# A change to a kernel

A Trainium2 kernel in raw Bass. Each change is traced through the code before it is run; then its result is given, and at the end why.

## The inputs

From the reference program:

~~~python
D_MODEL = 1024
BATCH = 1
SEQ = 128
DEPTH = 2
DEC_BATCH = 1
DEC_SEQ = 256
PAST_LEN = 128
GRID_W = 64
HEAD_DIM = 64
ATT_DIM = D_MODEL // 2
RWKV_DIM = D_MODEL // 4
CONV_DIM = D_MODEL // 4
MIX_DIM = ATT_DIM + RWKV_DIM + CONV_DIM
ATT_HEADS = ATT_DIM // HEAD_DIM
ATT_KV_HEADS = 2
ATT_GROUP = ATT_HEADS // ATT_KV_HEADS
KV_DIM = ATT_KV_HEADS * HEAD_DIM
WINDOW = 128
ATT_BLOCK = 128
ROPE_THETA = 10000.0
RWKV_HEADS = RWKV_DIM // HEAD_DIM
W_RANK = 32
A_RANK = 32
G_RANK = 64
RWKV_LNX_EPS = 64e-5
CONV_WIDTH = 3
CONV_GROUPS = CONV_DIM // HEAD_DIM
PEER_HEADS = 8
PEER_NKEYS = 128
PEER_EXPERTS = PEER_NKEYS * PEER_NKEYS
PEER_TOPK = 16
PEER_DKEY = 256
PEER_HALF = PEER_DKEY // 2
PEER_CHUNK = 128
LN_EPS = 1e-5
ALPHA = (2 * DEPTH) ** 0.25
BETA = (8 * DEPTH) ** -0.25
NEG = -1e30
IN_WIDTHS = (ATT_DIM, KV_DIM, KV_DIM,
             RWKV_DIM, RWKV_DIM, RWKV_DIM, 2 * W_RANK, 2 * A_RANK, G_RANK,
             CONV_DIM, CONV_DIM, CONV_DIM)
~~~

The reference program's inputs, by name, type and shape:

~~~text
x_prompt: float32 [1, 128, 1024]
x_sample: float32 [1, 256, 1024]
cache_k: float32 [1, 2, 128, 2, 64]
cache_v: float32 [1, 2, 128, 2, 64]
state_rwkv: float32 [1, 2, 2, 4, 64, 64]
c: float32 [1, 1024]
c_ctx: float32 [1024]
ln_in_g: float32 [1024]
ln_in_b: float32 [1024]
w_ada: float32 [2, 1024, 6144]
b_ada: float32 [2, 6144]
w_in: float32 [2, 1024, 2496]
w_out: float32 [2, 1024, 1024]
att_sink: float32 [2, 8]
rw_w0: float32 [2, 2, 256]
rw_w_up: float32 [2, 2, 32, 256]
rw_a0: float32 [2, 2, 256]
rw_a_up: float32 [2, 2, 32, 256]
rw_g_up: float32 [2, 64, 256]
rw_kk: float32 [2, 256]
rw_ka: float32 [2, 256]
rw_rk: float32 [2, 256]
rw_lnx_g: float32 [2, 256]
rw_lnx_b: float32 [2, 256]
conv_w: float32 [2, 3, 256]
ln1_g: float32 [2, 1024]
ln1_b: float32 [2, 1024]
ln2_g: float32 [2, 1024]
ln2_b: float32 [2, 1024]
peer_wq: float32 [2, 1024, 2048]
peer_subkeys: float32 [2, 8, 2, 128, 128]
peer_u: float32 [2, 16384, 1024]
peer_v: float32 [2, 16384, 1024]
~~~

## The kernel

This version passes the check below. Parts that the changes do not touch are left out, as marked.

~~~python
import numpy as np
import concourse.bass as bass
from concourse import mybir
from concourse.alu_op_type import AluOpType as ALU
from contextlib import ExitStack
ACT = mybir.ActivationFunctionType
AX = mybir.AxisListType
F32, F32R, BF16, U32 = mybir.dt.float32, mybir.dt.float32r, mybir.dt.bfloat16, mybir.dt.uint32
P = 128
D = 1024
KD = D // P
DEPTH = 2
TILES = 3
TOK = TILES * P
SEQ_OF_TILE = (0, 1, 1)
HD = 64
RANK = 32
CHUNK = 64
# ... lines 19 to 24 left out
ALPHA = (2 * DEPTH) ** 0.25
TOPK = 16
NK = 128
PH = 8
JG = 32
JSTEP = TOK * 1 // JG
# ... lines 31 to 40 stand in the diff
def filled(n):
    return 16 * (n // SLOTS + 1)
class Turns:
    def __init__(self, names, banks):
        self.n = {name: i for i, name in enumerate(names)}
        self.banks = banks
    def at(self, *name):
        i = self.n[name]
        return i % self.banks, i // self.banks
def layer_row(ap, l):
    row = ap[bass.ds(l, 1)]
    names = " ".join(f"x{i}" for i in range(len(ap.shape) - 1))
    first, rest = names.split(" ", 1) if " " in names else (names, "")
    return row.rearrange(f"a {names} -> (a {first}) {rest}")
def norm_steps(nc, dve, link, x, stats, mv, rstd, var_ready, std_ready, count, g, b, out):
    for h in range(2):
        ins = nc.vector.bn_stats(stats[:, 6 * h:6 * h + 6], x[:, 512 * h:512 * h + 512])
    link(ins)
    link(nc.vector.bn_aggr(mv, stats))
    nc.vector.tensor_scalar(mv[:, 1:2], mv[:, 1:2], LN_EPS, None, ALU.add).then_inc(var_ready, 1)
    dve.wait_ge(std_ready, count)
    link(nc.vector.reciprocal(rstd, rstd))
    link(nc.vector.tensor_scalar(out, x, mv[:, 0:1], rstd, ALU.subtract, ALU.mult))
    link(nc.vector.tensor_tensor(out, out, g, ALU.mult))
    return nc.vector.tensor_tensor(out, out, b, ALU.add)
def clear(nc, sems):
    for s in sems:
        nc.sync.sem_clear(s)
    nc.all_engine_barrier()
class Core:
    pass
def make_core(nc, ctx, dram):
    c = Core()
    c.nc, c.dram = nc, dram
    sb = lambda name, shape, dt=F32: ctx.enter_context(nc.sbuf_tensor(name, shape, dt))
    sem = lambda name: ctx.enter_context(nc.semaphore(name))
    c.ring = sb("ring", [P, SLOTS, PIECE])
    c.ident = sb("ident", [P, P])
# ... lines 79 to 221 stand in the diff
    count = [0]
    def link(ins):
        count[0] += 1
        ins.then_inc(done, 1)
        eng.wait_ge(done, count[0])
    return link
def project(c, l, pT):
# ... lines 229 to 236 stand in the diff
            def _(sp):
                for n in range(AT_IN + SLOTS, AT_OUT + SLOTS):
                    b, r = at("proj", 2 * (n - SLOTS - AT_IN) + 1)
                    sp.wait_ge(full[b], r + 1)
                    fill_slot(c, sp, l, n)
# ... lines 242 to 248 stand in the diff
                    nc.scalar.copy(pT[:, n, :], bank[b][:, 0:TOK]).then_inc(free[b], 1)
            @block.vector
            def _(dve):
                modulate(c, s, dve, 0, hT)
                for n in range(1, N_IN, 2):
                    b, r = at("proj", n)
                    dve.wait_ge(full[b], r + 1)
# ... lines 256 to 263 stand in the diff
                        pe.wait_ge(free[b], r + 1)
                for n in range(N_IN):
                    b, r = at("proj", n)
                    m = AT_IN + n // 2
                    pe.wait_ge(c.ring_full[slot(m)], filled(m))
                    pe.wait_ge(free[b], r)
                    w = c.ring[:, slot(m), :].rearrange("p (h k n) -> p h k n", h=2, k=KD)
                    for k in range(KD):
                        ins = nc.tensor.matmul(bank[b][:, 0:TOK], w[:, n % 2, k, :], hT[:, k, :],
# ... lines 273 to 280 stand in the diff
            for k in range(4):
                f = 4 * h + k
                ins = c.nc.tensor.transpose(s.bank[b][:, k * P:(k + 1) * P], x[:, t, f * P:(f + 1) * P], c.ident[:, :])
            ins.then_inc(s.full[b], 1)
# ... lines 285 to 295 left out
def attention(c, l, pT, mixT):
    nc, dram = c.nc, c.dram
    turns = [("rot", b) for b in range(5)] + [("avT",)]
# ... lines 299 to 303 left out
    with ExitStack() as ctx:
        s = Stage(c, ctx, "att", turns, ["tables_in", "k_out", "k_stored", "vdone", "pdone", "adone", "maxed", "expd",
                                         "sums", "scaled", "att_done", "conv_cols", "sink_exp"])
        at, bank, full, free, S = s.steps.at, s.bank, s.full, s.free, s.named
# ... lines 308 to 322 left out
        with nc.Block() as block:
            @block.sync
            def _(sp):
                for dst, src in ((cosT, dram["cosT"]), (sinT, dram["sinT"]), (rotate, dram["rotate"])):
                    sp.dma_start(dst[:, :], src).then_inc(S["tables_in"], 16)
                sp.dma_start(mask[:, :, :], dram["att_mask"]).then_inc(S["tables_in"], 16)
                sp.dma_start(sink[:, :], layer_row(dram["sink"], l)).then_inc(S["tables_in"], 16)
                sp.dma_start(conv_w[:, :, :], layer_row(dram["conv_w"], l)).then_inc(S["tables_in"], 16)
                sp.dma_start(cacheT[:, :], layer_row(dram["cache_kT"], l)).then_inc(S["tables_in"], 16)
                sp.dma_start(vkey[:, 0, :], layer_row(dram["cache_v"], l)).then_inc(S["tables_in"], 16)
                sp.dma_start(layer_row(dram["new_k"], l), pT[:, KB, 0:P]).then_inc(S["k_stored"], 16)
                sp.dma_start(layer_row(dram["new_v"], l), pT[:, VB, 0:P]).then_inc(S["k_stored"], 16)
                sp.wait_ge(S["k_stored"], 32)
            @block.gpsimd
            def _(pool):
# ... lines 338 to 352 left out
            def _(act):
                b, r = at("avT")
                act.wait_ge(full[b], r + 1)
                nc.scalar.copy(vkey[:, 1:4, :], bank[b][:, 0:TOK].rearrange("p (t n) -> p t n", t=TILES)).then_inc(free[b], 1)
                for t in range(TILES):
                    nk = 1 if t == 0 else 3
                    act.wait_ge(S["maxed"], t + 1)
                    for h in range(HEADS):
                        nc.scalar.activation(prob[:, t % 2, h, 0:nk * P], prob[:, t % 2, h, 0:nk * P], ACT.Exp,
                                             bias=row[:, t, 1, h:h + 1], accum_out=row[:, t, 2, h:h + 1])
                    nc.scalar.activation(row[:, t, 3, :], row[:, t, 3, :], ACT.Exp).then_inc(S["expd"], 1)
# ... lines 364 to 374 left out
            def _(dve):
# ... lines 376 to 386 left out
                for t in range(TILES):
# ... lines 388 to 414 left out
                    for bb in range(4):
                        b, r = at("att", t, bb)
                        dve.wait_ge(full[b], r + 1)
                        nc.vector.tensor_copy(mixT[:, bb, t * P:(t + 1) * P], bank[b][:, 0:P]).then_inc(free[b], 1)
# ... lines 419 to 467 left out
def rwkv(c, l, pT, mixT):
    nc, dram = c.nc, c.dram
    turns = [("decay", d, g) for d in range(2) for g in range(2)]
# ... lines 471 to 490 left out
    with ExitStack() as ctx:
# ... lines 492 to 494 left out
        at, bank, full, free, S = s.steps.at, s.bank, s.full, s.free, s.named
        cols, one_ka = s.sb("cols", [P, N_COLS]), s.sb("one_ka", [P, 2])
# ... lines 497 to 500 left out
        gate, kk, kdsum, y = (s.sb(n, [P, 2, TOK]) for n in ("gate", "kk", "kdsum", "y"))
# ... lines 502 to 529 left out
            def _(sp):
                sp.wait_ge(S["zeroed"], 1)
                for d in range(2):
                    for h in range(4):
                        rows = slice(HD * (h % 2), HD * (h % 2) + HD)
                        sp.dma_start(s_init[rows, d, h // 2, rows],
                                     dram["state_T"][bass.ds(l, 1), d, h].rearrange("a p n -> (a p) n")).then_inc(S["states_in"], 16)
                for d in range(2):
                    sp.wait_ge(S["state_out"], 2 * (d + 1))
                    for h in range(4):
                        rows = slice(HD * (h % 2), HD * (h % 2) + HD)
                        sp.dma_start(dram["new_state_T"][bass.ds(l, 1), d, h].rearrange("a p n -> (a p) n"),
                                     state_at(h // 2, 0, 2)[rows, rows]).then_inc(S["states"], 16)
                    sp.wait_ge(S["states"], 64 * (d + 1))
            @block.gpsimd
            def _(pool):
                nc.gpsimd.memset(s_init[:, :, :, :], 0.0).then_inc(S["zeroed"], 1)
                nc.gpsimd.memset(BK_tok[:, :, :, :, :, :], 0.0).then_inc(S["zeroed"], 1)
# ... lines 548 to 929 left out
        clear(nc, s.sems)
def output(c, l, mixT):
    nc, dram = c.nc, c.dram
    turns = [("out", n, t) for n in range(N_POUT) for t in range(TILES)]
    NW = PIECE // KD
    with ExitStack() as ctx:
        s = Stage(c, ctx, "output", turns, ["x_in", "vdone", "var_ready", "std_ready", "normed", "stored"])
        at, bank, full, free, S = s.steps.at, s.bank, s.full, s.free, s.named
        x, part, gates, gb = s.sb("x", [P, TILES, D]), s.sb("part", [P, TILES, D]), s.sb("gates", [P, 2, D]), s.sb("gb", [P, 2, D])
        stats, mv, rstd = s.sb("stats", [P, TILES, 12]), s.sb("mv", [P, TILES, 2]), s.sb("rstd", [P, TILES])
        with nc.Block() as block:
            @block.sync
            def _(sp):
                for n in range(AT_OUT + SLOTS, AT_Q + SLOTS):
                    b, r = at("out", n - SLOTS - AT_OUT, TILES - 1)
                    sp.wait_ge(full[b], r + 1)
                    fill_slot(c, sp, l, n)
            @block.scalar
            def _(act):
                load_for_norm(c, l, act, S["x_in"], x, gates, 0, gb, "ln1")
                for t in range(TILES):
                    act.wait_ge(S["var_ready"], t + 1)
                    nc.scalar.activation(rstd[:, t:t + 1], mv[:, t, 1:2], ACT.Sqrt).then_inc(S["std_ready"], 1)
                for t in range(TILES):
                    act.wait_ge(S["normed"], t + 1)
                    act.dma_start(c.x_dram[t], x[:, t, :]).then_inc(S["stored"], 16)
                act.wait_ge(S["stored"], 16 * TILES)
            @block.vector
            def _(dve):
                link = in_order(dve, S["vdone"])
                dve.wait_ge(S["x_in"], 16 * LOADS_FOR_NORM)
                for n in range(N_POUT):
                    for t in range(TILES):
                        b, r = at("out", n, t)
                        cols = slice(n * NW, (n + 1) * NW)
                        dve.wait_ge(full[b], r + 1)
                        nc.vector.tensor_tensor(part[:, t, cols], bank[b][:, 0:NW], gates[:, SEQ_OF_TILE[t], cols], ALU.mult).then_inc(free[b], 1)
# ... lines 967 to 970 left out
                for t in range(TILES):
                    link(nc.vector.scalar_tensor_tensor(x[:, t, :], x[:, t, :], ALPHA, part[:, t, :], ALU.mult, ALU.add))
                    norm_steps(nc, dve, link, x[:, t, :], stats[:, t, :], mv[:, t, :], rstd[:, t:t + 1], S["var_ready"],
                               S["std_ready"], t + 1, gb[:, 0, :], gb[:, 1, :], x[:, t, :]).then_inc(S["normed"], 1)
            @block.tensor
            def _(pe):
                for n in range(N_POUT):
                    m = AT_OUT + n
                    pe.wait_ge(c.ring_full[slot(m)], filled(m))
                    w = c.ring[:, slot(m), :].rearrange("p (k n) -> p k n", k=KD)
                    for t in range(TILES):
                        b, r = at("out", n, t)
                        pe.wait_ge(free[b], r)
                        for k in range(KD):
                            ins = nc.tensor.matmul(bank[b][:, 0:NW], mixT[:, k, t * P:(t + 1) * P], w[:, k, :],
                                                   start=(k == 0), stop=(k == KD - 1))
                        ins.then_inc(full[b], 1)
        clear(nc, s.sems)
LOADS_FOR_NORM = TILES + 4
def load_for_norm(c, l, eng, loaded, x, gates, which, gb, name):
# ... lines 991 to 1007 stand in the diff
        cand = s.sb("cand", [P, PH, TOPK * TOPK])
        best, pos = s.sb("best", [P, PH, TOPK]), s.sb("pos", [P, PH, TOPK], U32)
        half, halff = s.sb("half", [P, 2, PH * TOPK], U32), s.sb("halff", [P, 2, PH * TOPK])
# ... lines 1011 to 1013 left out
        rows = s.sb("rows", [P, 2, PH])
        rest = s.sb("rest", [P, TOK])
        gT = s.sb("gT", [P, TOK])
        with nc.Block() as block:
# ... lines 1018 to 1030 stand in the diff
                    b, r = at("q", n)
                    act.wait_ge(full[b], r + 1)
                    nc.scalar.copy(qT[:, n, :], bank[b][:, 0:TOK]).then_inc(free[b], 1)
                for t in range(TILES):
                    for n in range(HP // 4):
                        b, r = at("sc", t, n)
# ... lines 1037 to 1044 stand in the diff
                V = nc.vector
                modulate(c, s, dve, 1, hT)
                for t in range(TILES):
                    for h in range(2):
# ... lines 1049 to 1052 left out
                dve.wait_ge(S["keys_in"], 32)
                for t in range(TILES):
# ... lines 1055 to 1070 left out
                    for h in range(PH):
                        first = top[:, 2 * h, :].unsqueeze(2).to_broadcast([P, TOPK, TOPK])
# ... lines 1073 to 1093 left out
                    for w in range(2):
                        place = halff[:, w, :].unsqueeze(2).to_broadcast([P, PH * TOPK, TOPK])
# ... lines 1096 to 1104 left out
                    V.tensor_tensor(c3, best[:, :, :], best[:, :, 0:1].to_broadcast([P, PH, TOPK]),
                                    ALU.subtract).then_inc(S["exp_asked"], 1)
                    dve.wait_ge(S["exps"], t + 1)
                    link(V.tensor_reduce(rows[:, 0, :], c3, AX.X, ALU.add))
                    link(V.reciprocal(rows[:, 1, :], rows[:, 0, :]))
                    V.tensor_tensor(c3, c3, rows[:, 1, :].unsqueeze(2).to_broadcast([P, PH, TOPK]), ALU.mult).then_inc(S["routed"], 1)
                for t in range(TILES):
                    b, r = at("route", t)
                    dve.wait_ge(full[b], r + 1)
                    cols = slice(t * P, (t + 1) * P)
                    V.tensor_copy(route[:, 0:2, cols], bank[b][:, 0:2 * P].rearrange("p (w n) -> p w n", w=2))
                    link(V.tensor_copy(gT[:, cols], bank[b][:, 2 * P:3 * P]))
                link(V.tensor_copy(route[:, 2, :], gT[:, :]))
# ... lines 1118 to 1127 stand in the diff
                        pe.wait_ge(free[b], r + 1)
                for n in range(HP):
                    b, r = at("q", n)
                    m = AT_Q + n // 2
                    pe.wait_ge(c.ring_full[slot(m)], filled(m))
# ... lines 1133 to 1138 left out
                pe.wait_ge(S["keys_in"], 32)
# ... lines 1140 to 1142 left out
                for t in range(TILES):
                    for n in range(HP // 4):
                        b, r = at("sc", t, n)
                        pe.wait_ge(free[b], r)
                        for i in range(4):
# ... lines 1148 to 1160 stand in the diff
    STEPS = NK
    BT = TOK // JG
    UN = 4
    with ExitStack() as ctx:
        sem = lambda name: ctx.enter_context(nc.semaphore("exp_" + name))
        sb = lambda name, shape, dt=F32: ctx.enter_context(nc.sbuf_tensor("exp_" + name, shape, dt))
# ... lines 1167 to 1174 left out
        iota_in, zeroed = sem("iota_in"), sem("zeroed")
        u_hi, u_lo, v_hi, v_lo = sem("u_hi"), sem("u_lo"), sem("v_hi"), sem("v_lo")
        act_done, acc_done, w_done = sem("act_done"), sem("acc_done"), sem("w_done")
        gelu_done, wa_done, wa_hi, wa_lo = sem("gelu_done"), sem("wa_done"), sem("wa_hi"), sem("wa_lo")
        ai_ready, bj_hot, bj_ready, w_stored = sem("ai_ready"), sem("bj_hot"), sem("bj_ready"), sem("w_stored")
        sems = [iota_in, zeroed, u_hi, u_lo, v_hi, v_lo, act_done, acc_done, w_done, gelu_done, wa_done, wa_hi, wa_lo,
# ... lines 1181 to 1197 left out
        with nc.Block() as block:
            @block.sync
            def _(sp):
                sp.dma_start(iota[:, :], dram["iota"]).then_inc(iota_in, 16)
                with sp.Fori(1, STEPS // UN) as it:
                    for q in range(4):
                        steps_split = it * UN - UN + 2 * (q // 2 + 1)
                        if q % 2 == 0:
                            sp.wait_ge(u_lo, steps_split)
                        else:
                            sp.wait_ge(v_lo, steps_split * 2 + 1)
                        src = dram["uv"[q % 2]][bass.ds(l, 1), bass.ds(it * 2 + q // 2, 1)]
                        sp.dma_start(c.ring[:, at_slot(q), :], src.rearrange("a b p n -> (a b p) n")).then_inc(c.ring_full[at_slot(q)], 16)
            @block.gpsimd
            def _(pool):
# ... lines 1213 to 1225 left out
                def step(it, it8, chunk, u, j, last):
# ... lines 1227 to 1229 left out
                    for h in range(2):
                        cols = slice(512 * h, 512 * h + 512)
# ... lines 1232 to 1236 left out
            def _(act):
                def step(it, it8, chunk, u, j, last):
# ... lines 1239 to 1242 left out
                    nc.scalar.copy(was[:, u % 2, 0, :], wa[:, :]).then_inc(wa_hi, 1)
                    q = V_PIECE[u // 2]
                    act.wait_ge(c.ring_full[at_slot(q)], have(q, it))
                    for h in range(2):
                        cols = slice(512 * h, 512 * h + 512)
                        act.wait_ge(acc_done, 2 * j + (h + 2))
                        nc.scalar.copy(Vs[:, 0, cols], part_of(q, u)[:, cols]).then_inc(v_hi, 1)
# ... lines 1250 to 1252 left out
            def _(dve):
# ... lines 1254 to 1277 left out
                def split_u(it, u, j):
                    q = U_PIECE[u // 2]
                    dve.wait_ge(c.ring_full[at_slot(q)], have(q, it))
                    dve.wait_ge(act_done, j + 1)
                    V.tensor_copy(Us[:, u % 2, 0, :], part_of(q, u)).then_inc(u_hi, 1)
# ... lines 1283 to 1285 left out
                def step(it, it8, chunk, u, j, last):
# ... lines 1287 to 1293 left out
                    V.tensor_tensor(was[:, u % 2, 1, :], wa[:, :], was[:, u % 2, 0, :].bitcast(F32), ALU.subtract).then_inc(wa_lo, 1)
# ... lines 1295 to 1301 left out
            def _(pe):
# ... lines 1303 to 1312 left out
                def add_v(buf, first=False, last=False):
                    for h in range(2):
                        cols = slice(512 * h, 512 * h + 512)
# ... lines 1316 to 1340 left out
                    add_v((u + 1) % 2)
                    if chunk < CHUNKS - 1:
                        build_w(j + JG, u)
                main_loop(pe, step)
# ... lines 1345 to 1351 stand in the diff
        sem = lambda name: ctx.enter_context(nc.semaphore("fin_" + name))
        sb = lambda name, shape, dt=F32: ctx.enter_context(nc.sbuf_tensor("fin_" + name, shape, dt))
        x, part, gates, gb = sb("x", [P, TILES, D]), sb("part", [P, TILES, D]), sb("gates", [P, 2, D]), sb("gb", [P, 2, D])
        stats, mv, rstd = sb("stats", [P, TILES, 12]), sb("mv", [P, TILES, 2]), sb("rstd", [P, TILES])
        x_in, vdone, var_ready, std_ready, normed, stored = map(sem, ("x_in", "vdone", "var_ready", "std_ready", "normed", "stored"))
        with nc.Block() as block:
            @block.scalar
            def _(act):
                load_for_norm(c, l, act, x_in, x, gates, 1, gb, "ln2")
                for t in range(TILES):
                    act.wait_ge(var_ready, t + 1)
# ... lines 1363 to 1368 stand in the diff
                    sp.dma_start(dram["y"][t], x[:, t, :]).then_inc(stored, 16)
                sp.wait_ge(stored, 32 * TILES)
            @block.vector
            def _(dve):
                link = in_order(dve, vdone)
                dve.wait_ge(x_in, 16 * LOADS_FOR_NORM)
                for t in range(TILES):
                    for h in range(2):
                        cols = slice(512 * h, 512 * h + 512)
                        ins = nc.vector.tensor_tensor(part[:, t, cols], acc[2 * t + h][:, :], gates[:, SEQ_OF_TILE[t], cols], ALU.mult)
                    link(ins)
# ... lines 1380 to 1392 stand in the diff
                project(c, l, pT)
                attention(c, l, pT, mixT)
                rwkv(c, l, pT, mixT)
                output(c, l, mixT)
            with ExitStack() as mid:
                xs = mid.enter_context(nc.sbuf_tensor("xs", [P, 2, KD, TOK], F32R))
                route = mid.enter_context(nc.sbuf_tensor("route", [P, 5, TOK], BF16))
# ... lines 1400 to 1403 left out
def shape_constants():
# ... lines 1405 to 1410 left out
    for axis, pos in enumerate((t // HD, t % HD)):
# ... lines 1412 to 1416 left out
        for axis in range(2):
# ... lines 1418 to 1428 left out
        before = (s_ < t_) if d == 0 else (s_ > t_)
# ... lines 1430 to 1435 left out
    return {
        "ident": np.eye(P, dtype=f), "cosT": np.tile(cosT, (2, 1)), "sinT": np.tile(sinT, (2, 1)), "rotate": rot,
        "att_mask": mask, "gram_mask": gram.reshape(P, 2, 4 * P), "level_mask": level,
        "headones": (s_ // HD == t_ // HD).astype(f), "resets": resets,
        "iota16": np.tile(np.arange(TOPK, dtype=f), (P, 1)),
    }
def lay_out(i):
# ... lines 1443 to 1451 left out
    order = np.concatenate([np.r_[b * HD:(b + 1) * HD, (4 + b) * HD:(5 + b) * HD] for b in range(4)])
    w_in = cat([i["w_in"][:, :, order], i["w_in"][:, :, 512:]], axis=2)
    starts = [0, 128, 256, 384, 512, 640, 768, 896, 1024, 1152, 1280, 1408, 1536, 1664, 1728, 1856, 1984, 2112, 2240, 2368]
    w_in = cat([w_in[:, :, a:a + P] for a in starts], axis=2)
    w_out = cat([i["w_out"][:, order, :], i["w_out"][:, 512:, :]], axis=1)
    out = {
# ... lines 1458 to 1464 stand in the diff
        "v": tile(i["peer_v"].reshape(L, P, NK // 2, 2 * D).transpose(0, 2, 1, 3)),
        "cache_kT": tile(i["cache_k"][0].reshape(L, P, P).transpose(0, 2, 1)),
        "cache_v": i["cache_v"][0].reshape(L, P, P),
        "sink": np.repeat(i["att_sink"][:, None, :], P, axis=1),
# ... lines 1469 to 1487 left out
    dram = {k: nc.dram_tensor("in_" + k, v.shape, mybir.dt.from_np(v.dtype), kind="ExternalInput").ap() for k, v in arrays.items()}
# ... lines 1489 to 1495 left out
~~~

## The check

Each version is built for the chip and then run in the instruction-level simulator with its race detector on. The run must end, and the outputs must be finite and agree with the reference within bounds. A version can fail by a data race, a semaphore race, a deadlock, NaN or inf, wrong values, a read of memory that it has not written, or a refusal by the build. The simulator fills memory that was never written with NaN and refuses most reads of bytes that still belong to an earlier tile. The race detector takes semaphore waits and drains, with what follows from them, as order. Queue order serves between TensorE's matmuls and transposes, except in the row-tile case below; on another engine it does not order a compute instruction's write after an earlier compute instruction's read, whatever the distance. It also counts as data races, when nothing orders them, two engines on one PSUM bank and 32-partition quadrant, reads included; two matmuls from different row tiles of one tiling mode into one bank and quadrant; and two Pool instructions in which different Q7 cores both read or both write the same 16 partitions, the cores being counted from each operand's start partition. A wait on an engine's compute instruction covers its earlier compute instructions. Most reads of SBUF or PSUM bytes last written under another tensor's name are refused, padding included.

## Change 1, to the kernel above

~~~diff
--- before.py
+++ after.py
@@ -31,10 +31,14 @@
 SLOTS = 4
 PIECE = 2048
 N_ADA, N_PIN, N_POUT, N_PQ, N_PEXP = 24, 10, 4, 8, 128
-AT_IN = N_ADA
+AT_IN = 0
 AT_OUT = AT_IN + N_PIN
 AT_Q = AT_OUT + N_POUT
-AT_EXP = AT_Q + N_PQ
+AT_ADA = AT_Q + N_PQ
+AT_EXP = AT_ADA + N_ADA
+NW_ADA = PIECE // KD
+NEXT = DEPTH - 1
+assert DEPTH == 2
 C_W0, C_A0, C_KK, C_KA, C_RK, C_LG, C_LB, C_CW, N_COLS = 0, 4, 8, 10, 12, 14, 16, 18, 24
 def slot(n):
     return n % SLOTS
@@ -79,143 +83,137 @@
     c.mod_cols = sb("mod_cols", [P, 4, KD, 2])
     c.ring_full = [sem(f"ring_full{i}") for i in range(SLOTS)]
     c.x_dram = nc.dram_tensor("x_between_blocks", [TILES, P, D], F32, kind="Internal").ap()
-    c.gate_dram = nc.dram_tensor("gate_rows", [2, 2, D], F32, kind="Internal").ap()
+    c.gate_dram = nc.dram_tensor("gate_rows", [DEPTH + 1, 2, 2, D], F32, kind="Internal").ap()
+    c.silu, c.ones = sb("cond_silu", [P, KD, 2]), sb("ones", [1, 2])
     return c
 def piece_source(c, l, n):
-    for first, name in ((AT_EXP, "u"), (AT_Q, "wq"), (AT_OUT, "w_out"), (AT_IN, "w_in"), (0, "w_ada")):
+    for first, name in ((AT_EXP, "u"), (AT_ADA, "w_ada"), (AT_Q, "wq"), (AT_OUT, "w_out"), (AT_IN, "w_in")):
         if n >= first:
             break
     m = n - first
+    if name == "w_ada":
+        return c.dram[name][NEXT, m]
     if name == "u":
         name, m = ("u", "v")[m % 2], m // 2
     return c.dram[name][bass.ds(l, 1), m].rearrange("a p n -> (a p) n")
 def fill_slot(c, sp, l, n):
     sp.dma_start(c.ring[:, slot(n), :], piece_source(c, l, n)).then_inc(c.ring_full[slot(n)], 16)
-def input_norm(c):
+def ada_product(c, s, pe, rows, piece_full, count, ring_slot, n):
+    b, r = s.steps.at("ada", n)
+    pe.wait_ge(piece_full, count)
+    pe.wait_ge(s.free[b], r)
+    out, w = s.bank[b][0:2, 0:NW_ADA], c.ring[:, ring_slot, :].rearrange("p (k n) -> p k n", k=KD)
+    c.nc.tensor.matmul(out, c.ones[:, :], rows[0:1, n * NW_ADA:(n + 1) * NW_ADA], start=True, stop=False)
+    for k in range(KD):
+        ins = c.nc.tensor.matmul(out, c.silu[:, k, :], w[:, k, :], start=False, stop=(k == KD - 1))
+    ins.then_inc(s.full[b], 1)
+def ada_copy(c, s, act, rows, n):
+    b, r = s.steps.at("ada", n)
+    act.wait_ge(s.full[b], r + 1)
+    c.nc.scalar.copy(rows[:, n * NW_ADA:(n + 1) * NW_ADA], s.bank[b][0:2, 0:NW_ADA]).then_inc(s.free[b], 1)
+def ada_transposes(c, s, pe, rows):
+    b, r = s.steps.at("cols")
+    for n in range(N_ADA):
+        bb, rr = s.steps.at("ada", n)
+        pe.wait_ge(s.free[bb], rr + 1)
+    pe.wait_ge(s.free[b], r)
+    for i, q in enumerate((0, 1, 3, 4)):
+        for k in range(KD):
+            ins = c.nc.tensor.transpose(s.bank[b][:, 2 * (i * KD + k):2 * (i * KD + k) + 2],
+                                        rows[:, q * D + k * P:q * D + (k + 1) * P], c.ident[0:2, 0:2])
+    ins.then_inc(s.full[b], 1)
+def ada_columns(c, s, dve):
+    b, r = s.steps.at("cols")
+    dve.wait_ge(s.full[b], r + 1)
+    cols = s.bank[b][:, 0:64].rearrange("p (q k s) -> p q k s", q=4, k=KD)
+    c.nc.vector.tensor_copy(c.mod_cols[:, 0::2], cols[:, 0::2])
+    c.nc.vector.tensor_scalar(c.mod_cols[:, 1::2], cols[:, 1::2], 1.0, None, ALU.add).then_inc(s.free[b], 1)
+def store_gates(c, s, act, rows, place, stored):
+    for n in range(N_ADA):
+        b, r = s.steps.at("ada", n)
+        act.wait_ge(s.free[b], r + 1)
+    for i, q in enumerate((2, 5)):
+        act.dma_start(place[i], rows[:, q * D:(q + 1) * D]).then_inc(stored, 16)
+    act.wait_ge(stored, 32)
+def begin(c):
     nc, dram = c.nc, c.dram
     with ExitStack() as ctx:
-        sb = lambda name, shape, dt=F32: ctx.enter_context(nc.sbuf_tensor(name, shape, dt))
-        sem = lambda name: ctx.enter_context(nc.semaphore(name))
-        x = sb("in_x", [P, TILES, D])
-        gb = sb("in_gb", [P, 2, D])
-        stats, mv, rstd = sb("in_stats", [P, TILES, 12]), sb("in_mv", [P, TILES, 2]), sb("in_rstd", [P, TILES])
-        loaded, var_ready, std_ready, normed, stored, vdone = map(
-            sem, ("in_loaded", "in_var_ready", "in_std_ready", "in_normed", "in_stored", "in_vdone"))
+        s = Stage(c, ctx, "begin", [("ada", n) for n in range(N_ADA)] + [("cols",)],
+                  ["x_in", "gb_in", "cond_in", "bias_in", "var_ready", "std_ready", "normed", "stored", "vdone",
+                   "exp_ready", "cond_ready", "gates_stored"])
+        S = s.named
+        piece_full = [s.sem(f"piece_full{i}") for i in range(SLOTS)]
+        x, gb, rows = s.sb("x", [P, TILES, D]), s.sb("gb", [P, 2, D]), s.sb("rows", [2, 6 * D])
+        stats, mv, rstd = s.sb("stats", [P, TILES, 12]), s.sb("mv", [P, TILES, 2]), s.sb("rstd", [P, TILES])
+        cond, cexp = s.sb("cond", [P, KD, 2]), s.sb("cond_exp", [P, KD, 2])
         with nc.Block() as block:
             @block.sync
             def _(sp):
-                sp.dma_start(c.ident[:, :], dram["ident"]).then_inc(loaded, 16)
-                for t in range(TILES):
-                    sp.dma_start(x[:, t, :], dram["x_in"][t]).then_inc(loaded, 16)
-                for i in range(2):
-                    sp.dma_start(gb[:, i, :], dram["ln_in"][i].partition_broadcast(P)).then_inc(loaded, 16)
-                for t in range(TILES):
-                    sp.wait_ge(normed, t + 1)
-                    sp.dma_start(c.x_dram[t], x[:, t, :]).then_inc(stored, 16)
-                sp.wait_ge(stored, 16 * TILES)
+                sp.dma_start(cond[:, :, :], dram["cond"]).then_inc(S["cond_in"], 16)
+                sp.dma_start(rows[0:1, :], dram["b_ada"][0:1]).then_inc(S["bias_in"], 16)
+                for n in range(N_ADA + SLOTS):
+                    if n >= SLOTS:
+                        b, r = s.steps.at("ada", n - SLOTS)
+                        sp.wait_ge(s.full[b], r + 1)
+                    if n < N_ADA:
+                        sp.dma_start(c.ring[:, slot(n), :], dram["w_ada"][0, n]).then_inc(piece_full[slot(n)], 16)
+                    else:
+                        fill_slot(c, sp, 0, n - N_ADA)
             @block.scalar
             def _(act):
-                for t in range(TILES):
-                    act.wait_ge(var_ready, t + 1)
-                    nc.scalar.activation(rstd[:, t:t + 1], mv[:, t, 1:2], ACT.Sqrt).then_inc(std_ready, 1)
+                act.dma_start(c.ident[:, :], dram["ident"]).then_inc(S["gb_in"], 16)
+                for t in range(TILES):
+                    act.dma_start(x[:, t, :], dram["x_in"][t]).then_inc(S["x_in"], 16)
+                for i in range(2):
+                    act.dma_start(gb[:, i, :], dram["ln_in"][i].partition_broadcast(P)).then_inc(S["gb_in"], 16)
+                act.wait_ge(S["cond_in"], 16)
+                nc.scalar.activation(cexp[:, :, :], cond[:, :, :], ACT.Exp, scale=-1.0).then_inc(S["exp_ready"], 1)
+                for t in range(TILES):
+                    act.wait_ge(S["var_ready"], t + 1)
+                    nc.scalar.activation(rstd[:, t:t + 1], mv[:, t, 1:2], ACT.Sqrt).then_inc(S["std_ready"], 1)
+                    ada_copy(c, s, act, rows, t)
+                for n in range(TILES, N_ADA):
+                    ada_copy(c, s, act, rows, n)
+                for t in range(TILES):
+                    act.wait_ge(S["normed"], t + 1)
+                    act.dma_start(c.x_dram[t], x[:, t, :]).then_inc(S["stored"], 16)
+                store_gates(c, s, act, rows, c.gate_dram[0], S["gates_stored"])
+                act.wait_ge(S["stored"], 16 * TILES)
             @block.vector
             def _(dve):
-                count = [0]
-                def link(ins):
-                    count[0] += 1
-                    ins.then_inc(vdone, 1)
-                    dve.wait_ge(vdone, count[0])
-                dve.wait_ge(loaded, 16 * (TILES + 3))
-                for t in range(TILES):
-                    norm_steps(nc, dve, link, x[:, t, :], stats[:, t, :], mv[:, t, :], rstd[:, t:t + 1],
-                               var_ready, std_ready, t + 1, gb[:, 0, :], gb[:, 1, :], x[:, t, :]).then_inc(normed, 1)
-        clear(nc, [loaded, var_ready, std_ready, normed, stored, vdone])
-def modulation(c, l):
-    nc, dram = c.nc, c.dram
-    steps = Turns([("ada", n) for n in range(N_ADA)] + [("cols",)], 8)
-    NW = PIECE // KD
-    with ExitStack() as ctx:
-        sb = lambda name, shape, dt=F32: ctx.enter_context(nc.sbuf_tensor(name, shape, dt))
-        sem = lambda name: ctx.enter_context(nc.semaphore(name))
-        cond, cexp, silu = sb("cond", [P, KD, 2]), sb("cond_exp", [P, KD, 2]), sb("cond_silu", [P, KD, 2])
-        bias = sb("ada_bias", [2, 6 * D])
-        mod = sb("mod_rows", [2, 6 * D])
-        bank = [ctx.enter_context(nc.psum_tensor(f"mod_bank{i}", [P, 512], F32)) for i in range(8)]
-        full = [sem(f"mod_full{i}") for i in range(8)]
-        free = [sem(f"mod_free{i}") for i in range(8)]
-        loaded, exp_ready, vdone, gates_stored = map(sem, ("mod_loaded", "mod_exp", "mod_vdone", "gates_stored"))
-        cond_ready, gates_ready = sem("cond_ready"), sem("gates_ready")
-        sems = full + free + [loaded, exp_ready, vdone, gates_stored, cond_ready, gates_ready]
-        with nc.Block() as block:
-            @block.sync
-            def _(sp):
-                for n in range(AT_IN + SLOTS):
-                    if n >= SLOTS:
-                        b, r = steps.at("ada", n - SLOTS)
-                        sp.wait_ge(full[b], r + 1)
-                    fill_slot(c, sp, l, n)
-            @block.scalar
-            def _(act):
-                act.dma_start(cond[:, :, :], dram["cond"]).then_inc(loaded, 16)
-                act.dma_start(bias[:, :], layer_row(dram["b_ada"], l)).then_inc(loaded, 16)
-                act.wait_ge(loaded, 32)
-                nc.scalar.activation(cexp[:, :, :], cond[:, :, :], ACT.Exp, scale=-1.0).then_inc(exp_ready, 1)
-                act.wait_ge(gates_ready, 1)
-                for i, q in enumerate((2, 5)):
-                    act.dma_start(c.gate_dram[i], mod[:, q * D:(q + 1) * D]).then_inc(gates_stored, 16)
-                act.wait_ge(gates_stored, 32)
-            @block.vector
-            def _(dve):
-                dve.wait_ge(exp_ready, 1)
-                nc.vector.tensor_scalar(cexp[:, :, :], cexp[:, :, :], 1.0, None, ALU.add).then_inc(vdone, 1)
-                dve.wait_ge(vdone, 1)
-                nc.vector.reciprocal(cexp[:, :, :], cexp[:, :, :]).then_inc(vdone, 1)
-                dve.wait_ge(vdone, 2)
-                nc.vector.tensor_tensor(silu[:, :, :], cond[:, :, :], cexp[:, :, :], ALU.mult).then_inc(cond_ready, 1)
-                for n in range(N_ADA):
-                    b, r = steps.at("ada", n)
-                    dve.wait_ge(full[b], r + 1)
-                    ins = nc.vector.tensor_tensor(mod[:, n * NW:(n + 1) * NW], bank[b][0:2, 0:NW],
-                                                  bias[:, n * NW:(n + 1) * NW], ALU.add)
-                    ins.then_inc(free[b], 1)
-                b, r = steps.at("cols")
-                dve.wait_ge(full[b], r + 1)
-                cols = bank[b][:, 0:64].rearrange("p (q k s) -> p q k s", q=4, k=KD)
-                nc.vector.tensor_copy(c.mod_cols[:, 0::2], cols[:, 0::2])
-                nc.vector.tensor_scalar(c.mod_cols[:, 1::2], cols[:, 1::2], 1.0, None, ALU.add).then_inc(gates_ready, 1)
+                link = in_order(dve, S["vdone"])
+                nc.vector.memset(c.ones[:, :], 1.0)
+                dve.wait_ge(S["exp_ready"], 1)
+                link(nc.vector.tensor_scalar(cexp[:, :, :], cexp[:, :, :], 1.0, None, ALU.add))
+                link(nc.vector.reciprocal(cexp[:, :, :], cexp[:, :, :]))
+                nc.vector.tensor_tensor(c.silu[:, :, :], cond[:, :, :], cexp[:, :, :], ALU.mult).then_inc(S["cond_ready"], 1)
+                dve.wait_ge(S["x_in"], 16 * TILES)
+                dve.wait_ge(S["gb_in"], 16 * 3)
+                for t in range(TILES):
+                    norm_steps(nc, dve, link, x[:, t, :], stats[:, t, :], mv[:, t, :], rstd[:, t:t + 1], S["var_ready"],
+                               S["std_ready"], t + 1, gb[:, 0, :], gb[:, 1, :], x[:, t, :]).then_inc(S["normed"], 1)
+                ada_columns(c, s, dve)
             @block.tensor
             def _(pe):
-                pe.wait_ge(cond_ready, 1)
+                pe.wait_ge(S["cond_ready"], 1)
+                pe.wait_ge(S["bias_in"], 16)
                 for n in range(N_ADA):
-                    b, r = steps.at("ada", n)
-                    pe.wait_ge(c.ring_full[slot(n)], filled(n))
-                    pe.wait_ge(free[b], r)
-                    w = c.ring[:, slot(n), :].rearrange("p (k n) -> p k n", k=KD)
-                    for k in range(KD):
-                        ins = nc.tensor.matmul(bank[b][0:2, 0:NW], silu[:, k, :], w[:, k, :],
-                                               start=(k == 0), stop=(k == KD - 1))
-                    ins.then_inc(full[b], 1)
-                b, r = steps.at("cols")
-                for n in range(N_ADA - 8, N_ADA):
-                    bb, rr = steps.at("ada", n)
-                    pe.wait_ge(free[bb], rr + 1)
-                for i, q in enumerate((0, 1, 3, 4)):
-                    for k in range(KD):
-                        ins = nc.tensor.transpose(bank[b][:, 2 * (i * KD + k):2 * (i * KD + k) + 2],
-                                                  mod[:, q * D + k * P:q * D + (k + 1) * P], c.ident[0:2, 0:2])
-                ins.then_inc(full[b], 1)
-        clear(nc, sems)
+                    ada_product(c, s, pe, rows, piece_full[slot(n)], filled(n), slot(n), n)
+                pe.wait_ge(S["gb_in"], 16 * 3)
+                ada_transposes(c, s, pe, rows)
+        clear(nc, s.sems)
 class Stage:
     def __init__(self, c, ctx, name, turns, semaphores, banks=8):
         self.nc, self.ctx, self.name = c.nc, ctx, name
         self.steps = Turns(turns, banks)
         self.bank = [ctx.enter_context(c.nc.psum_tensor(f"{name}_bank{i}", [P, 512], F32)) for i in range(banks)]
+        self.sems = []
         self.full = [self.sem(f"full{i}") for i in range(banks)]
         self.free = [self.sem(f"free{i}") for i in range(banks)]
         self.named = {n: self.sem(n) for n in semaphores}
-        self.sems = self.full + self.free + list(self.named.values())
     def sem(self, name):
-        return self.ctx.enter_context(self.nc.semaphore(f"{self.name}_{name}"))
+        self.sems.append(self.ctx.enter_context(self.nc.semaphore(f"{self.name}_{name}")))
+        return self.sems[-1]
     def sb(self, name, shape, dt=F32):
         return self.ctx.enter_context(self.nc.sbuf_tensor(f"{self.name}_{name}", shape, dt))
 def in_order(eng, done):
@@ -229,8 +227,9 @@
     nc, dram = c.nc, c.dram
     turns = [("xT", t, h) for t in range(TILES) for h in range(2)] + [("proj", b) for b in range(N_IN)]
     with ExitStack() as ctx:
-        s = Stage(c, ctx, "project", turns, ["x_in"])
-        at, bank, full, free, x_in = s.steps.at, s.bank, s.full, s.free, s.named["x_in"]
+        s = Stage(c, ctx, "project", turns, [])
+        at, bank, full, free = s.steps.at, s.bank, s.full, s.free
+        x_in = [s.sem(f"x_in{t}") for t in range(TILES)]
         x, hT = s.sb("x", [P, TILES, D]), s.sb("hT", [P, KD, TOK])
         with nc.Block() as block:
             @block.sync
@@ -242,7 +241,7 @@
             @block.scalar
             def _(act):
                 for t in range(TILES):
-                    act.dma_start(x[:, t, :], c.x_dram[t]).then_inc(x_in, 16)
+                    act.dma_start(x[:, t, :], c.x_dram[t]).then_inc(x_in[t], 16)
                 for n in range(0, N_IN, 2):
                     b, r = at("proj", n)
                     act.wait_ge(full[b], r + 1)
@@ -256,8 +255,7 @@
                     nc.vector.tensor_copy(pT[:, n, :], bank[b][:, 0:TOK]).then_inc(free[b], 1)
             @block.tensor
             def _(pe):
-                pe.wait_ge(x_in, 16 * TILES)
-                transpose_x(c, s, pe, x)
+                transpose_x(c, s, pe, x, x_in)
                 for t in range(TILES):
                     for h in range(2):
                         b, r = at("xT", t, h)
@@ -273,8 +271,9 @@
                                                start=(k == 0), stop=(k == KD - 1))
                     ins.then_inc(full[b], 1)
         clear(nc, s.sems)
-def transpose_x(c, s, pe, x):
+def transpose_x(c, s, pe, x, x_in):
     for t in range(TILES):
+        pe.wait_ge(x_in[t], 16)
         for h in range(2):
             b, r = s.steps.at("xT", t, h)
             pe.wait_ge(s.free[b], r)
@@ -991,17 +990,24 @@
     for t in range(TILES):
         eng.dma_start(x[:, t, :], c.x_dram[t]).then_inc(loaded, 16)
     for i in range(2):
-        eng.dma_start(gates[:, i, :], c.gate_dram[which, i].partition_broadcast(P)).then_inc(loaded, 16)
+        gate = c.gate_dram[bass.ds(l, 1), which, i]
+        eng.dma_start(gates[:, i, :], gate.rearrange("a n -> (a n)").partition_broadcast(P)).then_inc(loaded, 16)
     for i in range(2):
         eng.dma_start(gb[:, i, :], layer_row(c.dram[name], l)[i].partition_broadcast(P)).then_inc(loaded, 16)
 def routing(c, l, xs, route):
     nc, dram = c.nc, c.dram
     HP = 2 * PH
     turns = [("xT", t, h) for t in range(TILES) for h in range(2)] + [("q", n) for n in range(HP)]
-    turns += [("sc", t, n) for t in range(TILES) for n in range(HP // 4)] + [("route", t) for t in range(TILES)]
+    turns += [("sc", t, n) for t in range(TILES) for n in range(HP // 4)]
+    PART = (10, 20, N_ADA)
+    for t in range(TILES):
+        turns += [("ada", n) for n in range(PART[t - 1] if t else 0, PART[t])] + [("route", t)]
+    turns += [("cols",)]
     with ExitStack() as ctx:
-        s = Stage(c, ctx, "route", turns, ["x_in", "keys_in", "vdone", "normed", "exp_asked", "exps", "routed", "split"])
+        s = Stage(c, ctx, "route", turns, ["bias_in", "gates_stored", "keys_in", "vdone", "normed", "exp_asked", "exps", "routed", "split"])
         at, bank, full, free, S = s.steps.at, s.bank, s.full, s.free, s.named
+        x_in = [s.sem(f"x_in{t}") for t in range(TILES)]
+        rows_mod = s.sb("rows_mod", [2, 6 * D])
         x, hT = s.sb("x", [P, TILES, D]), s.sb("hT", [P, KD, TOK])
         qT, keys, sc = s.sb("qT", [P, HP, TOK]), s.sb("keys", [P, HP, NK]), s.sb("sc", [P, HP, TILES, NK])
         top, idx, idxf = s.sb("top", [P, HP, TOPK]), s.sb("idx", [P, HP, TOPK], U32), s.sb("idxf", [P, HP, TOPK])
@@ -1018,13 +1024,15 @@
             @block.sync
             def _(sp):
                 for n in range(AT_Q + SLOTS, AT_EXP + SLOTS):
-                    b, r = at("q", 2 * (n - SLOTS - AT_Q) + 1)
+                    used = n - SLOTS
+                    b, r = at("q", 2 * (used - AT_Q) + 1) if used < AT_ADA else at("ada", used - AT_ADA)
                     sp.wait_ge(full[b], r + 1)
                     fill_slot(c, sp, l, n)
             @block.scalar
             def _(act):
                 for t in range(TILES):
-                    act.dma_start(x[:, t, :], c.x_dram[t]).then_inc(S["x_in"], 16)
+                    act.dma_start(x[:, t, :], c.x_dram[t]).then_inc(x_in[t], 16)
+                act.dma_start(rows_mod[0:1, :], dram["b_ada"][NEXT:NEXT + 1]).then_inc(S["bias_in"], 16)
                 act.dma_start(keys[:, :, :], layer_row(dram["subkeys_T"], l)).then_inc(S["keys_in"], 16)
                 act.dma_start(iota16[:, :], dram["iota16"]).then_inc(S["keys_in"], 16)
                 for n in range(HP):
@@ -1037,8 +1045,11 @@
                         act.wait_ge(full[b], r + 1)
                         nc.scalar.copy(sc[:, 4 * n:4 * n + 4, t, :], bank[b][:, :].rearrange("p (h n) -> p h n", h=4)).then_inc(free[b], 1)
                 for t in range(TILES):
+                    for n in range(PART[t - 1] if t else 0, PART[t]):
+                        ada_copy(c, s, act, rows_mod, n)
                     act.wait_ge(S["exp_asked"], t + 1)
                     nc.scalar.activation(chosen[:, 2, :], chosen[:, 2, :], ACT.Exp).then_inc(S["exps"], 1)
+                store_gates(c, s, act, rows_mod, c.gate_dram[bass.ds(l + 1, 1)].rearrange("a i s n -> (a i) s n"), S["gates_stored"])
             @block.vector
             def _(dve):
                 link = in_order(dve, S["vdone"])
@@ -1118,10 +1129,10 @@
                 link(V.tensor_tensor(rest[:, :], gT[:, :], route[:, 2, :], ALU.subtract))
                 link(V.tensor_copy(route[:, 3, :], rest[:, :]))
                 V.tensor_tensor(route[:, 4, :], rest[:, :], route[:, 3, :], ALU.subtract)
+                ada_columns(c, s, dve)
             @block.tensor
             def _(pe):
-                pe.wait_ge(S["x_in"], 16 * TILES)
-                transpose_x(c, s, pe, x)
+                transpose_x(c, s, pe, x, x_in)
                 for t in range(TILES):
                     for h in range(2):
                         b, r = at("xT", t, h)
@@ -1148,13 +1159,18 @@
                             ins = nc.tensor.matmul(bank[b][:, i * P:(i + 1) * P], qT[:, 4 * n + i, t * P:(t + 1) * P],
                                                    keys[:, 4 * n + i, :], start=True, stop=True)
                         ins.then_inc(full[b], 1)
-                for t in range(TILES):
+                pe.wait_ge(S["bias_in"], 16)
+                for t in range(TILES):
+                    for n in range(PART[t - 1] if t else 0, PART[t]):
+                        m = AT_ADA + n
+                        ada_product(c, s, pe, rows_mod, c.ring_full[slot(m)], filled(m), slot(m), n)
                     b, r = at("route", t)
                     pe.wait_ge(S["routed"], t + 1)
                     pe.wait_ge(free[b], r)
                     for w in range(3):
                         ins = nc.tensor.transpose(bank[b][:, w * P:(w + 1) * P], chosen[:, w, :], c.ident[:, :])
                     ins.then_inc(full[b], 1)
+                ada_transposes(c, s, pe, rows_mod)
         clear(nc, s.sems)
 def experts(c, l, xs, route, acc):
     nc, dram = c.nc, c.dram
@@ -1345,7 +1361,7 @@
                 pe.wait_ge(wa_lo, STEPS + 1)
                 pe.wait_ge(v_lo, 2 * STEPS + 1)
                 add_v(1, last=True)
-        clear(nc, sems)
+        clear(nc, sems + c.ring_full)
 def finish(c, l, acc):
     nc, dram = c.nc, c.dram
     with ExitStack() as ctx:
@@ -1363,6 +1379,8 @@
                     nc.scalar.activation(rstd[:, t:t + 1], mv[:, t, 1:2], ACT.Sqrt).then_inc(std_ready, 1)
             @block.sync
             def _(sp):
+                for n in range(SLOTS):
+                    fill_slot(c, sp, NEXT, n)
                 for t in range(TILES):
                     sp.wait_ge(normed, t + 1)
                     sp.dma_start(c.x_dram[t], x[:, t, :]).then_inc(stored, 16)
@@ -1380,13 +1398,12 @@
                     link(nc.vector.scalar_tensor_tensor(x[:, t, :], x[:, t, :], ALPHA, part[:, t, :], ALU.mult, ALU.add))
                     norm_steps(nc, dve, link, x[:, t, :], stats[:, t, :], mv[:, t, :], rstd[:, t:t + 1], var_ready,
                                std_ready, t + 1, gb[:, 0, :], gb[:, 1, :], x[:, t, :]).then_inc(normed, 1)
-        clear(nc, [x_in, vdone, var_ready, std_ready, normed, stored] + c.ring_full)
+        clear(nc, [x_in, vdone, var_ready, std_ready, normed, stored])
 def build(nc, dram):
     with ExitStack() as ctx:
         c = make_core(nc, ctx, dram)
-        input_norm(c)
+        begin(c)
         with nc.Fori(0, DEPTH) as l:
-            modulation(c, l)
             with ExitStack() as mid:
                 pT = mid.enter_context(nc.sbuf_tensor("pT", [P, N_IN, TOK], F32))
                 mixT = mid.enter_context(nc.sbuf_tensor("mixT", [P, KD, TOK], F32))
@@ -1458,7 +1475,7 @@
         "x_in": cat([i["x_prompt"].reshape(1, P, D), i["x_sample"].reshape(2, P, D)]),
         "ln_in": np.stack([i["ln_in_g"], i["ln_in_b"]]),
         "cond": tile(np.stack([i["c_ctx"], i["c"][0]]).reshape(2, KD, P).transpose(2, 1, 0)),
-        "b_ada": np.stack([i["b_ada"]] * 2, axis=1),
+        "b_ada": i["b_ada"],
         "w_ada": blocks(i["w_ada"], PIECE // KD), "w_in": blocks(w_in, P), "w_out": blocks(w_out, PIECE // KD),
         "wq": blocks(i["peer_wq"], P),
         "u": tile(i["peer_u"].reshape(L, P, NK // 2, 2, KD, P).transpose(0, 2, 5, 3, 4, 1)).reshape(L, NK // 2, P, PIECE),
~~~

### Trace

1. Hunks in order.
- Constants: piece order becomes w_in at 0, w_out 10, wq 14, w_ada 22, experts 46.
- Core: `gate_dram` gains a leading DEPTH + 1; `c.silu`, `c.ones` are new persistent SBUF tensors.
- Helpers: `ada_product`, `ada_copy`, `ada_transposes`, `ada_columns`, `store_gates`.
- `begin` replaces `input_norm` and `modulation`, with 24 ada turns, cols, and its own `piece_full` semaphores.
- `Stage.sem` now registers each semaphore.
- `project` and `transpose_x`: one `x_in` semaphore per tile.
- `load_for_norm`: gates indexed by `l`.
- `routing`: ada turns interleaved with route turns, cols last, `rows_mod`, gate stores.
- `experts` clears `ring_full`; `finish` refills four slots and no longer clears them.
- `build` and `lay_out`: calls changed, `b_ada` is now [2, 6144].

2. Do ring positions still agree? Old AT_EXP was 24 + 10 + 4 + 8 = 46; new is 0 + 10 + 4 + 8 + 24 = 46. Slot 46 % 4 = 2 and the count base before experts are unchanged. `project` starts at m = 0 and expects `filled(0)` = 16. In `begin`, n = 24..27 calls `fill_slot(c, sp, 0, 0..3)`, which supplies 16 on each `ring_full`. The earlier 24 loads go to `piece_full`, so `filled(23)` = 96 on slot 3 matches its six loads. The counts agree.

3. Can a ring load in `begin` overwrite a piece still being read? Load n waits for `full[b]` of ada n-4, incremented on the last matmul of that product. For n = 4: bank 0, value 1. For n = 27: ada 23, bank 7, r = 2, value 3. The full wait closes this.

4. Who writes the operands of the bias matmul? `nc.vector.memset(c.ones[:, :], 1.0)` precedes the silu multiply on Vector, whose `cond_ready` the PE awaits; that wait covers the memset. `rows[0:1, :]` comes from the bias DMA, awaited by `bias_in` 16. Shapes: ones [1,2] against [1,256] (PIECE // KD = 256) gives [2,256], both rows the bias. `start=True` on it and `start=False` on the eight following make one group. `ada_copy` overwrites rows[:, n*256...] only after `full[b]`, hence after that bias read. Each slice is read once. No race here.

5. Turns in `begin`: 24 ada on eight banks give r = 0..2, and cols is turn 24, bank 0, r = 3. `free[0]` receives increments from ada 0, 8, 16, so 3 is reached. Scalar makes all of these copies. Its first three sit between Sqrt activations that wait `var_ready` 1..3; Vector needs x_in 48 and gb_in 48, both issued earlier by Scalar. No cycle. The transposes also wait for gb_in 48, covering `ident`. `begin` ends.

6. Gates and the next stages. `store_gates(... c.gate_dram[0] ...)` waits for Scalar's own copies through `free`, then for 32. `output` at l = 0 reads gate_dram[0], after a barrier. Routing writes index l + 1, at most 2, inside the three rows. `project` waits `x_in[t]` 16 per tile before its transposes; one DMA increments each, so no partial count can be mistaken.

7. Routing turn numbers now, by hand. xT is 0..5, q is 6..21, sc is 22..33. With PART = (10, 20, 24): ada 0..9 are turns 34..43, route 0 is 44, ada 10..19 are 45..54, route 1 is 55, ada 20..23 are 56..59, route 2 is 60, cols is 61. On eight banks, route 0 is bank 4, r = 5; route 1 is bank 7, r = 6; route 2 is bank 4, r = 7.

8. Do route turns free their banks? In the earlier version they were the last turns, so nobody needed that. The Vector lines are `dve.wait_ge(full[b], r + 1)`, `V.tensor_copy(route[:, 0:2, cols], ...)`, and `link(V.tensor_copy(gT[:, cols], ...))`. `link` increments `done`, here `vdone`; the first copy increments nothing. The next printed line follows directly, and no hunk touches these. So no route turn increments `free`.

9. Who uses bank 4 after turn 44? Turn 52, which is ada 17 (45 is ada 10, 52 is ada 17), r = 6. `ada_product` does `pe.wait_ge(s.free[b], r)`, i.e. free[4] >= 6. Supply: turns 4 (xT), 12 (q), 20 (q), 28 (sc), 36 (ada 2) give five. Turn 44 would be the sixth and gives none. The xT increment lies in omitted `modulate` lines, but the PE loop treats it as reaching r + 1 = 1, and later q turns wait the same sequence, so one per turn is the scheme.

10. Do the turns before 52 proceed? ada 10, turn 45, bank 5, r = 5: freed by 5, 13, 21, 29, 37. ada 13, turn 48, bank 0, r = 6: freed by 0, 8, 16, 24, 32, 40. ada 16, turn 51, bank 3, r = 6: 3, 11, 19, 27, 35, 43. All pass. Route 0 needs `routed` 1; Scalar has copied ada 0..9 and answers `exp_asked` 1, so it passes too. PE then stops at ada 17.

11. Could anything rescue it? Scalar at t = 1 copies ada 10..16, then waits `full[4]` >= 7 for ada 17. Vector at t = 1 increments `exp_asked` to 2 and waits `exps` 2, which Scalar issues only after ada 10..19. PE waits on `free[4]`. Even Vector's read of route 0 stands after its whole t loop, behind `exps` 3, so an increment placed on that read would arrive only beyond the stalled point. SP likewise waits for the full of ada 17. All four are stuck, in layer 0, on every schedule.

12. Remaining places. `cols` is turn 61, bank 5, r = 7: turns 5, 13, 21, 29, 37, 45, 53 are xT, q, q, sc and ada, so only routes lack a free. `rows_mod` adds 24 KiB per partition to routing; the full total cannot be formed because lines 1011 to 1013 are absent. In `finish`, the refill targets slots whose last readers and semaphore clears lie before the `experts` barrier, so the four loads have quiet slots.

13. Weighing: a missing increment on `free[4]`, reinforced by a cycle through `exps`, stops the first layer's routing for certain. An SBUF refusal would come earlier but is only possible, with part of the sum unseen. The forecast is a deadlock at ada 17.

Verdict before the run: it deadlocks (chance of passing: 3 in 100).

### Result

The version deadlocked.

~~~text
DeadlockException: Deadlock detected!
simulate(): machine quiescent with 52 timeline(s) still parked — deadlock:
  core 0 I-4185: parked on SemWait { wait: SyncWait { sync_type: semaphore, id: 245, ant_name: Some("route_full4"), wait_mode: sem_ge_imm, wait_value: Some(7), wait_reg: None }, receive_overhead_ns: 0 }
  core 0 I-4311: parked on SemWait { wait: SyncWait { sync_type: semaphore, id: 245, ant_name: Some("route_full4"), wait_mode: sem_ge_imm, wait_value: Some(7), wait_reg: None }, receive_overhead_ns: 8 }
  core 0 I-4763: parked on SemWait { wait: SyncWait { sync_type: semaphore, id: 128, ant_name: Some("route_exps"), wait_mode: sem_ge_imm, wait_value: Some(2), wait_reg: None }, receive_overhead_ns: 7 }
[cut]
~~~

## Trying a fix

Steps 8 to 11 found it: `route_full4` at 7 is ada 17's product, awaited by Scalar and SP, and `route_exps` at 2 is Vector's wait. The other parked lines are cut. Route 0 must free bank 4 inside Vector's `t` loop, before `exps` 2.

~~~diff
--- before.py
+++ after.py
@@ -1120,10 +1120,9 @@
                     link(V.reciprocal(rows[:, 1, :], rows[:, 0, :]))
                     V.tensor_tensor(c3, c3, rows[:, 1, :].unsqueeze(2).to_broadcast([P, PH, TOPK]), ALU.mult).then_inc(S["routed"], 1)
-                for t in range(TILES):
                     b, r = at("route", t)
                     dve.wait_ge(full[b], r + 1)
                     cols = slice(t * P, (t + 1) * P)
-                    V.tensor_copy(route[:, 0:2, cols], bank[b][:, 0:2 * P].rearrange("p (w n) -> p w n", w=2))
                     link(V.tensor_copy(gT[:, cols], bank[b][:, 2 * P:3 * P]))
+                    V.tensor_copy(route[:, 0:2, cols], bank[b][:, 0:2 * P].rearrange("p (w n) -> p w n", w=2)).then_inc(free[b], 1)
                 link(V.tensor_copy(route[:, 2, :], gT[:, :]))
                 link(V.tensor_tensor(rest[:, :], gT[:, :], route[:, 2, :], ALU.subtract))
~~~

Vector now empties route t right after `routed` t + 1, so `free[4]` reaches 6 before ada 17 and 7 before route 2. PE needs nothing later from Vector to issue route t, so no new cycle forms. The linked gT copy precedes the increment, which covers both reads. Remaining risks are left-out loop lines that reuse `b`, `r` or `cols`, and a race that the deadlock hid in the later stages; neither shows in the printed lines. Chance of passing: 82 in 100.

The patched version passed the check.

The run confirms that the moved read ends the deadlock and that no race stood behind it in the simulated run; the patched version was not run on a chip. The patch cures the fault and keeps the interleaved ada turns. It adds an order: Vector waits for the transposes of route `t` before its work on the next tile. The pass also settles the guess about left-out lines that might reuse `b`, `r` or `cols`.

## Why change 1 failed

The decisive rule is the kernel's own: a turn may take a bank only at `pe.wait_ge(s.free[b], r)`, so each earlier turn on that bank must give one increment. Before the change the route turns came last, and no later turn waited for their banks. A chip would hang too, since these are plain semaphore waits that nothing can meet; the Trainium skill's page on debugging hangs names unsatisfiable semaphore waits as a cause.

The trace in hindsight. Steps 7 to 11 decided it: the turn numbers, the route turns without a `free` increment, and ada 17 stopped at `free[4]` >= 6. Step 9 rested on the omitted `modulate` lines for turn 4's increment, inferred from `pe.wait_ge(free[b], r + 1)`. Step 12 left the SBUF total open; the failing version reached simulation, so the build did not refuse it. Step 11 also foresaw that an increment on Vector's late read would not help, and the patched version indeed moves that read into Vector's `t` loop.

To carry over. When turns are inserted after ones that used to be last in a bank rotation, recount the bank's `free` increments up to each new turn, and check that the consumer which must give them is not itself behind a wait on the later turns.
